# A change to a kernel

A Trainium2 kernel in raw Bass. Each change is traced through the code before it is run; then its result is given, and at the end why.

## The inputs

From the reference program:

~~~python
D_MODEL = 1024
BATCH = 1
SEQ = 256
DEPTH = 1
CTX_LEN = 256
GRID_W = 64
D_RNN = 1024
RNN_HEADS = 4
RNN_HEAD_DIM = D_RNN // RNN_HEADS
CONV_W = 4
LRU_C = 8.0
D_POOL = 1024
POOL_WINDOWS = (2, 4, 8, 16)
POOL_GROUP = D_POOL // len(POOL_WINDOWS)
IN_COLS = 2 * D_RNN + D_POOL + 2 * D_MODEL
N_EXPERTS = 32
TOP_K = 4
D_FF = 1024
SWIGLU_LIMIT = 7.0
SWIGLU_ALPHA = 1.702
EPS = 1e-6
kernel_name = 'hybrid_rglru_pool_moe_block'
_drawn_inputs = setup_inputs
def setup_inputs(seed: int = 0) -> dict:
    key = jax.random.key(seed)
    ks = iter(jax.random.split(key, 40))
    f32 = jnp.float32
    L = DEPTH
    def nrm(shape, scale):
        return jax.random.normal(next(ks), shape, f32) * scale
    def gain(shape):
        return 1.0 + 0.05 * jax.random.normal(next(ks), shape, f32)
    u = jax.random.uniform(next(ks), (L, 2, D_RNN), f32, minval=0.9, maxval=0.999)
    a0 = u ** (1.0 / LRU_C)
    lam = jnp.log(a0) - jnp.log1p(-a0)
    return {
        'x': nrm((BATCH, SEQ, D_MODEL), 1.0),
        'c': nrm((BATCH, D_MODEL), 1.0),
        'ctx': nrm((BATCH, CTX_LEN, D_MODEL), 1.0),
        'c_ctx': nrm((D_MODEL,), 1.0),
        'w_mod': nrm((L, D_MODEL, 6 * D_MODEL), 0.5 * D_MODEL ** -0.5),
        'b_mod': nrm((L, 6 * D_MODEL), 0.02),
        'norm_pre_mix': gain((L, D_MODEL)),
        'norm_post_mix': gain((L, D_MODEL)),
        'norm_pre_ffn': gain((L, D_MODEL)),
        'norm_post_ffn': gain((L, D_MODEL)),
        'w_in': nrm((L, D_MODEL, IN_COLS), D_MODEL ** -0.5),
        'conv_w': nrm((L, CONV_W, D_RNN), CONV_W ** -0.5),
        'conv_b': nrm((L, D_RNN), 0.02),
        'lru_wa': nrm((L, 2, RNN_HEADS, RNN_HEAD_DIM, RNN_HEAD_DIM), RNN_HEAD_DIM ** -0.5),
        'lru_ba': nrm((L, 2, D_RNN), 0.02),
        'lru_wx': nrm((L, 2, RNN_HEADS, RNN_HEAD_DIM, RNN_HEAD_DIM), RNN_HEAD_DIM ** -0.5),
        'lru_bx': nrm((L, 2, D_RNN), 0.02),
        'lru_lambda': lam,
        'pool_w': nrm((L, len(POOL_WINDOWS), POOL_GROUP, POOL_GROUP), POOL_GROUP ** -0.5),
        'pool_scale': 1.0 + 0.1 * jax.random.normal(next(ks), (L, D_POOL), f32),
        'w_rnn_proj': nrm((L, D_RNN, D_MODEL), D_RNN ** -0.5),
        'w_pool_proj': nrm((L, D_POOL, D_MODEL), D_POOL ** -0.5),
        'w_out': nrm((L, D_MODEL, D_MODEL), D_MODEL ** -0.5),
        'router_w': nrm((L, D_MODEL, N_EXPERTS), D_MODEL ** -0.5),
        'router_b': nrm((L, N_EXPERTS), 0.01),
        'exp_w1': nrm((L, N_EXPERTS, D_MODEL, 2 * D_FF), D_MODEL ** -0.5),
        'exp_b1': nrm((L, N_EXPERTS, 2 * D_FF), 0.02),
        'exp_w2': nrm((L, N_EXPERTS, D_FF, D_MODEL), D_FF ** -0.5),
        'exp_b2': nrm((L, N_EXPERTS, D_MODEL), 0.02),
    }
def setup_inputs(seed=0):
    import zlib
    import numpy as np
    out = dict(_drawn_inputs(seed))
    spreads = {}
    factors = {'norm_post_ffn': 4.13, 'lru_ba': 8.0, 'lru_bx': 8.0, 'exp_b1': 8.0, 'exp_b2': 8.0}
    for name, (base, spread) in spreads.items():
        noise = np.random.default_rng([zlib.crc32(name.encode()), seed]).standard_normal(out[name].shape)
        drawn = base * np.exp(spread * noise) if base else spread * noise
        out[name] = __import__('jax').numpy.asarray(drawn.astype(out[name].dtype))
    for name, factor in factors.items():
        out[name] = (out[name] * factor).astype(out[name].dtype)
    return out
~~~

## The kernel

This version passes the check below. Parts that the changes do not touch are left out, as marked.

~~~python
from contextlib import ExitStack
import numpy as np
import concourse.bass as bass
from concourse import mybir
F32 = mybir.dt.float32
I32 = mybir.dt.int32
U32 = mybir.dt.uint32
ALU = mybir.AluOpType
ACT = mybir.ActivationFunctionType
AX = mybir.AxisListType
ds = bass.ds
P = 128
D = 1024
KT = D // P
SEQ = 256
CTX = 256
TOK = CTX + SEQ
TT = SEQ // P
HEADS = 4
ROW = 64
ROWS = SEQ // ROW
PAD = 8
PROW = ROW + 2 * PAD
CONV = 4
E = 32
# ... lines 26 to 32 stand in the diff
NP = E + 1
FIXED = NP - 2
LAST = (E - 2) * CPI
ITEMS = NP + MORE
EPS = 1e-6
LIMIT = 7.0
ALPHA = 1.702
CHUNK = 256
CW = KT * CHUNK
BANK = 512
HALF = 512
# ... lines 44 to 65 left out
def front_plan():
    plan = [("vec", 0, "V")]
    plan += [("xt", k, "VA"[k % 2]) for k in range(KT)]
    plan += [("xr", j, "A") for j in range(4)]
    for s in range(2 * HEADS):
        plan += [("lru", s, None), ("xr", s + 4, "A") if s < 4 else ("xp", s - 4, "A")]
    for kind in ("gg", "mr", "mp"):
        plan += [(kind, c, "A") for c in range(4)]
    plan += [("pw", g, "A") for g in range(4)]
    plan += [("rs", n, "A") for n in range(8)]
# ... lines 76 to 82 stand in the diff
    with ctx:
        def sb(name, shape, dt=F32):
            return ctx.enter_context(nc.sbuf_tensor(name, shape, dt))
        def sem(name):
            return ctx.enter_context(nc.semaphore(name))
        arena = sb("arena", [P, NSLOT * CW])
# ... lines 89 to 94 left out
        RB = sb("RB", [P, 1408])
# ... lines 96 to 98 left out
        psum = [ctx.enter_context(nc.psum_tensor(f"bank{b}", [P, BANK], F32)) for b in range(8)]
        ident = sb("ident", [P, P])
        ones = sb("ones", [P, P])
# ... lines 102 to 110 left out
        sT = sb("sT", [P, 32 * KT])
        small = sb("small", [P, 160])
        lamw = sb("lamw", [P, 8 * 16])
        amod = sb("amod", [P, 2 * KT])
        stat = sb("stat", [P, 32])
        b1r = sb("b1r", [P, HALF])
# ... lines 117 to 122 stand in the diff
        rank = sb("rank", [P, TT * E])
        comb = sb("comb", [P, TT * E])
        xin = arena[:, XC * CW:(XC + 2) * CW].rearrange("p (t d) -> p t d", t=4)
        xc = arena[:, XC * CW:(XC + 2) * CW].rearrange("p (j t) -> p j t", j=KT)
# ... lines 127 to 133 left out
        x1 = x1b[:, :].rearrange("p (t d) -> p t d", t=TT)
        vtok = vtokb[:, :].rearrange("p (t d) -> p t d", t=TT)
        mG = temps[:, 2048:4096].rearrange("p (t d) -> p t d", t=TT)
        vT = temps[:, 0:2048].rearrange("p (j t) -> p j t", j=KT)
        scratch = slot(M2, D)
# ... lines 139 to 141 left out
        row = {"g1": slot(ROWS_AT, D), "sc2": arena[:, ROWS_AT * CW + D:(ROWS_AT + 1) * CW], "sh2": b2buf[:, :], "g2": g2row[:, :]}
# ... lines 143 to 154 left out
        dec = thr
        brow = {g: arena[:, TMP * CW + n * D:TMP * CW + (n + 1) * D] for n, g in enumerate(("g1", "sh2", "sc2", "g2"))}
        nrow = {g: arena[:, TMP * CW + (n + 4) * D:TMP * CW + (n + 5) * D] for n, g in enumerate(("g1", "sc2", "g2"))}
# ... lines 158 to 163 stand in the diff
        ew = RB[:, 96:104].rearrange("p (t k) -> p t k", t=TT)
        mask = RB[:, 128:192].rearrange("p (t e) -> p t e", t=TT)
        oh = RB[:, 192:448].rearrange("p (t k e) -> p t k e", t=TT, k=TOPK)
        ohw = RB[:, 448:704].rearrange("p (t k e) -> p t k e", t=TT, k=TOPK)
        cnt = RB[0:MORE, 704:736]
        ovr = RB[0:MORE, 736:832].rearrange("p (r e) -> p r e", r=3)
# ... lines 170 to 184 left out
        sel = hot[:, 0:128].rearrange("p (t c) -> p t c", t=TT)
        selw = hot[:, 128:384].rearrange("p (t c) -> p t c", t=TT)
        gt = hot[:, 384:640]
        xg = temps[:, 0:512].rearrange("p (h j c) -> p h j c", h=2, j=4)
        xgt = temps[:, 512:1024]
        actT = temps[:, 1024:1536].rearrange("p (h j c) -> p h j c", h=2, j=4)
        yS = temps[:, 1536:2048]
        glu, sg, lin, actf = (temps[:, 2048 + q * HALF:2560 + q * HALF] for q in range(4))
# ... lines 193 to 195 left out
        ring_landed = [sem(f"ring_landed{r}") for r in range(RING)]
        expert_landed = [sem(f"expert_landed{n}") for n in range(WSLOTS)]
        vecs_landed, tokens_landed, late_landed = sem("vecs_landed"), sem("tokens_landed"), sem("late_landed")
        xres_landed, b2_landed = sem("xres_landed"), sem("b2_landed")
        w_used = sem("w_used")
        mod_landed = [sem(f"mod_landed{n}") for n in range(KT)]
        gm_landed = [sem(f"gm_landed{q}") for q in range(4)]
        mod_used, mod_turned, gm_done, uT_act, uT_dve = (
            sem(n) for n in ("mod_used", "mod_turned", "gm_done", "uT_act", "uT_dve"))
        modrow_ready, coef_read, wo_landed, wo_done = (
            sem(n) for n in ("modrow_ready", "coef_read", "wo_landed", "wo_done"))
        mout_ready = sem("mout_ready")
# ... lines 208 to 213 stand in the diff
        consts_ready, pads_ready = sem("consts_ready"), sem("pads_ready")
        job_done = sem("job_done")
        read_act, read_dve = sem("read_act"), sem("read_dve")
        ssq_ready, rstd_var, rstd_root, tok_scaled = sem("ssq_ready"), sem("rstd_var"), sem("rstd_root"), sem("tok_scaled")
        silu_th, silu_ready = sem("silu_th"), sem("silu_ready")
        lam_abs, lam_exp, lru_consts = sem("lam_abs"), sem("lam_exp"), sem("lru_consts")
        mod_ready = sem("mod_ready")
        conv_done = sem("conv_done")
        gates_done, gates_read, coef_ready, lru_done = sem("gates_done"), sem("gates_read"), sem("coef_ready"), sem("lru_done")
        gelu_ready, yrnn_ready, pool_ready = sem("gelu_ready"), sem("yrnn_ready"), sem("pool_ready")
        merged_ready = sem("merged_ready")
        ssq2_ready, var2, root2, x1_ready, v_ready, ssq3_ready, var3, root3 = (
            sem(n) for n in ("ssq2_ready", "var2", "root2", "x1_ready", "v_ready", "ssq3_ready", "var3", "root3"))
        neg_max, exps_ready, mask_ready, comb_ready = (
            sem(n) for n in ("neg_max", "exps_ready", "mask_ready", "comb_ready"))
        table_ready, table_done, items_ready = sem("table_ready"), sem("table_done"), sem("items_ready")
        sel_ready, selw_ready, gather_done = sem("sel_ready"), sem("selw_ready"), sem("gather_done")
        glu_ready, sig_ready, act_ready = sem("glu_ready"), sem("sig_ready"), sem("act_ready")
        spread_done, gt_ready, y_ready, scatter_done = (
            sem(n) for n in ("spread_done", "gt_ready", "y_ready", "scatter_done"))
        ssq4_ready, var4, root4, out_ready = sem("ssq4_ready"), sem("var4"), sem("root4"), sem("out_ready")
        act_warm = sem("act_warm")
        act_chain, dve_chain, pool_chain, tail_chain = sem("act_chain"), sem("dve_chain"), sem("pool_chain"), sem("tail_chain")
        plan = front_plan()
        number, reads = {}, {"A": 0, "V": 0}
        read_at = []
        for kind, n, reader in plan:
# ... lines 241 to 250 left out
        def read_of(kind, n):
            reader, count = read_at[number[kind, n]]
            return (read_act if reader == "A" else read_dve), count
# ... lines 254 to 257 left out
        for kind, n, _ in plan:
# ... lines 259 to 319 left out
        def _(sp):
            def load_expert(q, e, c):
                s = (q * CPI + c) % WSLOTS
                sp.dma_start((w1_at if c < 4 else w2_at)[s], expert_src(e, c)).then_inc(expert_landed[s], 16)
            load_vectors(sp, (ROWS1 + ROWS2)[0::2])
            for k in range(KT):
                sp.dma_start(slot(MOD_SLOTS[k]), w_mod[k * P:(k + 1) * P, 0:CW]).then_inc(mod_landed[k], 16)
            for n, parts in enumerate(chunks):
                if n >= RING:
                    sp.wait_ge(*chunk_used(n - RING))
                else:
                    sp.wait_ge(mod_used, n + 1)
                at = RING_SLOTS[n % RING] * CW
                for src, o in parts:
# ... lines 334 to 339 left out
                    sp.dma_start(dst, src).then_inc(ring_landed[n % RING], 16)
                if n == chunk_no["mr", 3]:
                    sp.wait_ge(lru_done, 2 * HEADS)
                    for g, c in (("g1", 2), ("sh2", 3), ("sc2", 4), ("g2", 5)):
                        sp.dma_start(brow[g], xrows(I["b_mod"][0:1, c * D:(c + 1) * D])).then_inc(brow_landed, 16)
                    for g, name in (("g1", "norm_post_mix"), ("sc2", "norm_pre_ffn"), ("g2", "norm_post_ffn")):
                        sp.dma_start(nrow[g], xrows(I[name])).then_inc(brow_landed, 16)
                if n == chunk_no["pp", 2]:
                    sp.wait_ge(job_done, number["mp", 3] + 1)
                    load_expert(0, 0, 0)
                if n == chunk_no["pp", 3]:
                    sp.wait_ge(job_done, number["pw", 3] + 1)
                    load_expert(0, 0, 1)
                if n == chunk_no["rp", 0]:
                    sp.wait_ge(job_done, number["rs", 7] + 1)
# ... lines 355 to 357 left out
            sp.wait_ge(rows_ready, 1)
            load_expert(0, 0, 2)
            load_expert(0, 0, 3)
            sp.wait_ge(*chunk_used(chunk_no["rp", 1]))
            sp.wait_ge(*chunk_used(chunk_no["rp", 2]))
            load_expert(0, 0, 4)
            sp.wait_ge(*chunk_used(chunk_no["rp", 3]))
            load_expert(0, 0, 5)
            sp.dma_start(x1, I["x"][0].rearrange("(t p) d -> p t d", p=P)).then_inc(xres_landed, 16)
# ... lines 367 to 373 stand in the diff
            for q in range(1, E - 1):
                if q == FETCHED:
                    sp.wait_ge(items_ready, 1)
                e = q if q < FETCHED else sp.value_load(tabE[0:1, q + (q > TWICE):q + (q > TWICE) + 1], min_val=0, max_val=E - 1)
                for c in range(CPI):
                    n = q * CPI + c - WSLOTS
                    if n >= 0:
                        sp.wait_ge(w_used, place_done(n // CPI) * CPI + n % CPI + 1)
                        load_expert(q, e, c)
            last_item = sp.value_load(more[0:1, 0:1], min_val=0, max_val=MORE - 1) + (NP - 1)
            with sp.Fori(NP - 1, last_item + 1) as i:
                e = sp.value_load(tabE[0:1, ds(i, 1)], min_val=0, max_val=E - 1)
                for c in range(CPI):
                    sp.wait_ge(w_used, (i - 1) * CPI + (c + 1))
                    load_expert(E - 2, e, c)
            for t in range(TT):
                for half in range(2):
                    r = slice(half * HALF, (half + 1) * HALF)
                    sp.wait_ge(out_ready, 2 * t + half + 1)
                    sp.dma_start(out[0, t * P:(t + 1) * P, r], x1[:, t, r]).then_inc(out_written, 16)
            sp.wait_ge(out_written, 16 * 2 * TT)
        @block.gpsimd
        def _(pool):
            g = nc.gpsimd
            chain = [0]
            def link(ins):
                chain[0] += 1
                ins.then_inc(pool_chain, 1)
                pool.wait_ge(pool_chain, chain[0])
# ... lines 403 to 426 left out
            for n in range(16):
                k, h, q = n // 2, n % 2, GM_AT[n]
                if n == GM_EARLY:
                    pool.wait_ge(lru_done, 2 * HEADS)
# ... lines 431 to 451 left out
        def _(pe):
            mm = nc.tensor.matmul
            job = [0]
            def start_job(kind, n):
                m = job[0]
                if (kind, n) in TAIL_BANK:
                    if (kind, n) in BANK_AFTER:
                        pe.wait_ge(*read_of(*BANK_AFTER[kind, n]))
# ... lines 460 to 462 left out
                if m >= 4:
                    reader, count = read_at[m - 4]
                    pe.wait_ge(read_act if reader == "A" else read_dve, count)
# ... lines 466 to 482 left out
            def first_bias():
                pe.wait_ge(late_landed, 16 * 6)
                pe.wait_ge(bsel_ready, 1)
                pe.wait_ge(*read_of("vt", 0))
# ... lines 487 to 493 left out
            def bank_read(b):
                pe.wait_ge(*read_of(*max((key for key in number if bank_of(*key) is psum[b]), key=lambda key: number[key])))
# ... lines 496 to 506 left out
            for kind, n, _ in plan:
                if kind == "lru":
# ... lines 509 to 512 left out
                    if n:
                        pe.wait_ge(gates_read, n)
# ... lines 515 to 540 left out
                elif kind == "xr":
                    w = arrive("xr", n - n % 2).rearrange("p (k n) -> p k n", k=KT)
                    j = n % 2
                    for k in range(KT):
                        if n == 0:
                            pe.wait_ge(uT_act if k % 2 else uT_dve, k // 2 + 1)
                        last = mm(b[:, :], w[:, k, j * P:(j + 1) * P], uT[:, k, :], start=(k == 0), stop=(k == KT - 1))
                    end_job(last)
# ... lines 549 to 554 stand in the diff
                    src = {"rp": gT, "pp": ypT}.get(kind, uT[:, :, CTX:TOK])
                    for j in range(2):
                        for k in range(KT):
                            last = mm(b[:, j * SEQ:(j + 1) * SEQ], w[:, k, j * P:(j + 1) * P], src[:, k, :],
# ... lines 559 to 573 left out
                elif kind == "vt":
                    t, q = n // 2, n % 2
                    if n == 0:
                        pe.wait_ge(merged_ready, 4)
                        pe.wait_ge(gates_read, 2 * HEADS)
                        pe.wait_ge(wo_landed, 16 * 4)
# ... lines 580 to 593 stand in the diff
                        wo(1, 1, 2, 6)
# ... lines 595 to 603 stand in the diff
                elif kind == "rk" and n == 0:
                    wo(1, 1, 6, KT)
                    pe.wait_ge(mask_ready, 1)
                    end_job(mm(b[:, 0:E], upper[:, :], mask[:, 0, :], start=True, stop=True))
                elif kind == "rk":
                    fill(b, FILL[2])
                    mm(b[:, 0:E], ones[:, :], mask[:, 0, :], start=True, stop=False)
                    pe.wait_ge(mask_ready, 2)
                    end_job(mm(b[:, 0:E], upper[:, :], mask[:, 1, :], start=False, stop=True))
                    mm(psum[2][:, 0:E], ones[:, :], mask[:, 0, :], start=True, stop=False)
                    mm(psum[2][:, 0:E], ones[:, :], mask[:, 1, :], start=False, stop=True).then_inc(cnt_done, 1)
            def turn_weights():
                pe.wait_ge(comb_ready, 1)
                pe.wait_ge(*read_of("vt", 2))
# ... lines 618 to 639 stand in the diff
                        k = 2 * c + r
                        for q in range(2):
                            for h in range(2):
                                o = q * D + h * HALF
                                last = mm(psum[4 + q][h * SLOTS:(h + 1) * SLOTS, :], xg[:, k // 4, k % 4, :],
                                          w1_at[s][:, r, o:o + HALF], start=False, stop=(k == KT - 1))
                    last.then_inc(w_used, 1)
# ... lines 647 to 671 left out
            def bias_rows():
                pe.wait_ge(ct_read, 1)
                pe.wait_ge(cnt_read, 1)
                pe.wait_ge(b2_landed, 16)
                for t in range(TT):
                    for half in range(2):
                        mm(psum[2 * t + half][:, :], combT[:, t * P:(t + 1) * P], b2s[:, half * 512:(half + 1) * 512],
# ... lines 679 to 689 stand in the diff
                else:
                    scatter(i - 1)
                if first:
                    bank_read(6)
                if not last:
                    gather(i + 1)
# ... lines 696 to 701 left out
                if not last:
                    turn_tokens(i + 1)
                pe.wait_ge(selw_ready, i + 1)
                for t in range(TT):
                    turned = nc.tensor.transpose(psum[5][:, t * P:(t + 1) * P], selw[:, t, :], ident[:, :])
# ... lines 707 to 716 stand in the diff
            last_item = pe.value_load(more[0:1, 0:1], min_val=0, max_val=MORE - 1) + (NP - 1)
            with pe.Fori(FIXED, last_item) as i:
                item(i)
# ... lines 720 to 722 left out
        def _(act):
# ... lines 724 to 726 left out
            def link(ins):
                chain[0] += 1
                ins.then_inc(act_chain, 1)
                act.wait_ge(act_chain, chain[0])
            def job_of(kind, n):
                act.wait_ge(job_done, number[kind, n] + 1)
                return bank_of(kind, n)
            act.wait_ge(read_dve, 1)
            a.activation(small[:, 0:16], vecT[:, 0:16], ACT.Tanh, scale=0.5).then_inc(silu_th, 1)
# ... lines 736 to 743 left out
            a.activation(stat[:, 8:12], stat[:, 4:8], ACT.Sqrt).then_inc(rstd_root, 1)
            for q in range(4):
                act.dma_start(b1r[q * E:(q + 1) * E, :], I["exp_b1"][0][:, q * HALF:(q + 1) * HALF]).then_inc(late_landed, 16)
            act.dma_start(rw[:, :].rearrange("p (k e) -> p k e", k=KT),
                          I["router_w"][0].rearrange("(k p) e -> p k e", p=P)).then_inc(late_landed, 16)
            act.dma_start(rb[:, :], I["router_b"].broadcast_to([P, E])).then_inc(late_landed, 16)
            for k in range(1, KT, 2):
                b = job_of("xt", k)
                a.activation(uT[:, k, :], b[:, :], ACT.Copy).then_inc(read_act, 1)
            act.wait_ge(mod_ready, 1)
            for k in range(1, KT, 2):
                act.wait_ge(read_act, read_at[number["xt", k]][1])
# ... lines 756 to 762 left out
            def take_xr(j):
# ... lines 764 to 766 left out
                a.activation(xrp[:, j % 2, :, 2:2 + CTX], b[:, :].rearrange("p (s t) -> p s t", s=2),
                             ACT.Copy).then_inc(read_act, 1)
# ... lines 769 to 771 left out
            for s in range(2 * HEADS):
# ... lines 773 to 780 left out
                ins.then_inc(gates_read, 1)
                act.wait_ge(gates_read, s + 1)
# ... lines 783 to 792 left out
                else:
# ... lines 794 to 798 left out
                    ins.then_inc(read_act, 1)
            for c in range(4):
                b = job_of("gg", c)
                a.activation(x1b[:, c * 512:(c + 1) * 512], b[:, :], ACT.Copy).then_inc(read_act, 1)
            act.wait_ge(read_act, read_at[number["gg", 3]][1])
            a.activation(x1b[:, :], x1b[:, :], ACT.Gelu_apprx_tanh).then_inc(gelu_ready, 1)
            for kind, dst in (("mr", m1), ("mp", m2)):
                if kind == "mp":
                    act.wait_ge(gm_done, GM_EARLY)
                for c in range(4):
                    b = job_of(kind, c)
                    a.activation(dst[:, c * 512:(c + 1) * 512], b[:, :], ACT.Tanh, scale=0.5).then_inc(read_act, 1)
            for gi in range(4):
# ... lines 812 to 816 left out
                ins.then_inc(read_act, 1)
            for n in range(8):
                b = job_of("rs", n)
                r = row[ACC_ROWS[n // 4][n % 4 // 2]]
# ... lines 821 to 826 stand in the diff
                a.activation(scratch[:, h * HALF:(h + 1) * HALF], psum[2 * t + h][:, :], ACT.Square, scale=0.5,
                             accum_out=small[:, 64 + 2 * t + h:65 + 2 * t + h]).then_inc(ssq2_ready, 1)
                act.wait_ge(ssq2_ready, 2 * t + h + 1)
# ... lines 830 to 845 stand in the diff
            square_mix(1, 0)
            take_turned(0)
            square_mix(1, 1)
            roots(1)
            take_turned(1)
            for t in range(TT):
# ... lines 852 to 863 stand in the diff
                a.activation(sg, glu, ACT.Sigmoid, scale=ALPHA).then_inc(sig_ready, 1)
                if not last:
                    take_tokens(i + 1)
                act.wait_ge(spread_done, i + 1)
                a.activation(gt, psum[5][:, 0:SEQ], ACT.Copy).then_inc(gt_ready, 1)
                if last:
# ... lines 870 to 876 stand in the diff
            last_item = act.value_load(more[0:1, 0:1], min_val=0, max_val=MORE - 1) + (NP - 1)
            with act.Fori(FIXED, last_item) as i:
                item(i)
            item(last_item, last=True)
            def square_out(t, half):
                act.wait_ge(scatter_done, last_item * 2 + (t + 1))
                if half == 0:
                    act.wait_ge(mout_ready, t + 1)
                n = 2 * half + t
                a.activation(glu, psum[2 * t + half][:, :], ACT.Square,
                             accum_out=small[:, 32 + n:33 + n]).then_inc(ssq4_ready, 1)
                act.wait_ge(ssq4_ready, 2 * t + (1 if half else 2))
            def root_out(t):
                act.wait_ge(var4, t + 1)
                a.activation(small[:, 40 + t:41 + t], small[:, 38 + t:39 + t], ACT.Sqrt).then_inc(root4, 1)
# ... lines 892 to 899 stand in the diff
        def _(dve):
            v = nc.vector
            chain = [0]
            def link(ins):
                chain[0] += 1
                ins.then_inc(dve_chain, 1)
                dve.wait_ge(dve_chain, chain[0])
            def job_of(kind, n):
                dve.wait_ge(job_done, number[kind, n] + 1)
                return bank_of(kind, n)
# ... lines 910 to 912 left out
            v.tensor_copy(vecT[:, :], b[:, 0:NVEC]).then_inc(read_dve, 1)
            dve.wait_ge(read_dve, 1)
# ... lines 915 to 926 left out
            v.tensor_scalar(stat[:, 4:8], stat[:, 0:4], 1.0 / D, EPS, ALU.mult, ALU.add).then_inc(rstd_var, 1)
            dve.wait_ge(rstd_root, 1)
            link(v.reciprocal(stat[:, 8:12], stat[:, 8:12]))
            for t in range(4):
                v.tensor_scalar(xin[:, t, :], xin[:, t, :], stat[:, 8 + t:9 + t], None, ALU.mult).then_inc(tok_scaled, 1)
            for k in range(0, KT, 2):
                b = job_of("xt", k)
                v.tensor_copy(uT[:, k, :], b[:, :]).then_inc(read_dve, 1)
# ... lines 935 to 968 left out
            def conv(j):
                dve.wait_ge(read_act, read_at[number["xr", j]][1])
# ... lines 971 to 973 left out
                for w in range(1, CONV):
                    ins = v.scalar_tensor_tensor(o, x[:, :, w:w + CTX], col("conv_w", w * KT + j), o,
# ... lines 976 to 992 left out
            for s in range(2 * HEADS):
# ... lines 994 to 1014 left out
                if d:
                    link(ins)
                    for j in range(2):
                        q = 2 * h + j
                        ins = v.tensor_tensor(hT[:, q, :], hT[:, q, :], hs[:, j, CTX:TOK][:, ::-1], ALU.add)
# ... lines 1020 to 1034 left out
            for gi in range(4):
                dve.wait_ge(read_act, read_at[number["xp", gi]][1])
# ... lines 1037 to 1058 left out
            dve.wait_ge(read_act, read_at[number["rs", 7]][1])
            dve.wait_ge(brow_landed, 16 * 7)
            for g in ("g1", "sh2", "sc2", "g2"):
                ins = v.tensor_tensor(row[g], row[g], brow[g], ALU.add)
            link(ins)
            v.scalar_tensor_tensor(row["g1"], row["g1"], 0.5, nrow["g1"], ALU.mult, ALU.mult)
            v.scalar_tensor_tensor(row["sc2"], row["sc2"], 1.0, nrow["sc2"], ALU.add, ALU.mult)
            v.tensor_tensor(row["g2"], row["g2"], nrow["g2"], ALU.mult).then_inc(rows_ready, 1)
            dve.wait_ge(rows_ready, 1)
            for c in range(4):
                r = slice(c * 512, (c + 1) * 512)
                if c == 0:
# ... lines 1071 to 1082 stand in the diff
                                          ALU.is_equal)
                ins.then_inc(sel_ready, 1)
            def weighted(e, r):
                for t in range(TT):
# ... lines 1087 to 1094 left out
            def tokens_of(t):
                dve.wait_ge(ssq2_ready, 2 * t + 2)
                link(v.tensor_tensor(stat[:, 12 + t:13 + t], small[:, 64 + 2 * t:65 + 2 * t], small[:, 65 + 2 * t:66 + 2 * t], ALU.add))
                v.tensor_scalar(stat[:, 14 + t:15 + t], stat[:, 12 + t:13 + t], 1.0 / D, EPS, ALU.mult, ALU.add).then_inc(var2, 1)
                link(mix_half(t, 1))
# ... lines 1100 to 1120 stand in the diff
                link(v.tensor_copy(ixf[:, t, :], ixu[:, 8 * t:8 * t + 8]))
                xb = ixf[:, t, 0:TOPK].rearrange("p (k e) -> p k e", e=1).broadcast_to([P, TOPK, E])
                link(v.tensor_tensor(oh[:, t], ib, xb, ALU.is_equal))
                v.tensor_reduce(mask[:, t, :], oh[:, t].rearrange("p k e -> p e k"), AX.X, ALU.add).then_inc(mask_ready, 1)
                v.tensor_scalar(stat[:, 28 + t:29 + t], mx[:, t, 0:1], -1.0, None, ALU.mult).then_inc(neg_max, 1)
            def take_rank(t):
                b = job_of("rk", t)
                dve.wait_ge(mask_ready, t + 1)
                ins = v.scalar_tensor_tensor(rank_v[:, t, :], b[:, 0:E], 1.0, mask[:, t, :], ALU.add, ALU.mult)
                ins.then_inc(read_dve, 1)
                dve.wait_ge(*((read_dve, read_at[number["rk", t]][1])))
# ... lines 1132 to 1141 left out
            v.tensor_copy(cnt, psum[2][0:MORE, 0:E]).then_inc(cnt_read, 1)
            dve.wait_ge(exps_ready, TT)
# ... lines 1144 to 1147 left out
            for t in range(TT):
                wb = ew[:, t, :].rearrange("p (k e) -> p k e", e=1).broadcast_to([P, TOPK, E])
                ins = v.tensor_tensor(ohw[:, t], oh[:, t], wb, ALU.mult)
            link(ins)
            v.tensor_reduce(comb_v, ohw.rearrange("p t k e -> p t e k"), AX.X, ALU.add).then_inc(comb_ready, 1)
            dve.wait_ge(comb_ready, 1)
            weighted(0, 0)
            dve.wait_ge(cnt_read, 1)
# ... lines 1156 to 1175 left out
            for r in range(3):
                ins = v.scalar_tensor_tensor(posr[:, r, :], exc, float(r + 1), ovr[:, r, :], ALU.add, ALU.mult)
            link(ins)
            for q, vals in enumerate((ecol, rcol)):
                ins = v.scalar_tensor_tensor(look[:, q, :], posr.rearrange("p r e -> p (r e)"), jcol[0:MORE, 0:1],
                                             vals[0:MORE, :], ALU.is_equal, ALU.mult)
            link(ins)
            v.tensor_reduce(tabf, look, AX.X, ALU.add).then_inc(table_ready, 1)
# ... lines 1184 to 1194 left out
            def item(i, last=False):
                def step(ins, n):
                    ins.then_inc(dve_chain, 1)
                    dve.wait_ge(dve_chain, i * STEPS + (base + n))
                if not last:
                    if isinstance(i, int):
                        e1, r1 = i + 1, int(i == TWICE)
                        if i + 1 >= FETCHED:
                            e1 = dve.value_load(tabE[0:1, i + 1:i + 2], min_val=0, max_val=E - 1)
# ... lines 1204 to 1217 stand in the diff
                if not last:
                    dve.wait_ge(spread_done, i + 1)
                    weighted(e1, r1)
# ... lines 1221 to 1228 left out
            def then(ins):
                tail[0] += 1
                ins.then_inc(tail_chain, 1)
                dve.wait_ge(tail_chain, tail[0])
            def mout_half(t, half):
                if half:
                    dve.wait_ge(ssq4_ready, 2 * t + 1)
                else:
# ... lines 1237 to 1255 stand in the diff
        "exp_w1", "exp_b1", "exp_w2", "exp_b2"]
def kernel(**inputs):
    import concourse.bacc as bacc
# ... lines 1259 to 1269 left out
~~~

## The check

Each version is built for the chip and then run in the instruction-level simulator with its race detector on. The run must end, and the outputs must be finite and agree with the reference within bounds. A version can fail by a data race, a semaphore race, a deadlock, NaN or inf, wrong values, a read of memory that it has not written, or a refusal by the build. The simulator fills memory that was never written with NaN and refuses most reads of bytes that still belong to an earlier tile. The race detector takes semaphore waits and drains, with what follows from them, as order. Queue order serves between TensorE's matmuls and transposes, except in the row-tile case below; on another engine it does not order a compute instruction's write after an earlier compute instruction's read, whatever the distance. It also counts as data races, when nothing orders them, two engines on one PSUM bank and 32-partition quadrant, reads included; two matmuls from different row tiles of one tiling mode into one bank and quadrant; and two Pool instructions in which different Q7 cores both read or both write the same 16 partitions, the cores being counted from each operand's start partition. A wait on an engine's compute instruction covers its earlier compute instructions. Most reads of SBUF or PSUM bytes last written under another tensor's name are refused, padding included.

## Change 1, to the kernel above

~~~diff
--- before.py
+++ after.py
@@ -26,7 +26,7 @@
 TOPK = 4
 SLOTS = 64
 MORE = 16
-FILL = (6, 1, 1)
+FILL = (3, 0, 1)
 CPI = 6
 FETCHED = 2
 TWICE = 15
@@ -76,7 +76,7 @@
     plan += [("pp", c, "V") for c in range(4)]
     plan += [("rp", c, "V") for c in range(4)]
     for t in range(TT):
-        plan += [("vt", 2 * t, "A"), ("vt", 2 * t + 1, "V"), ("lg", t, "V"), ("rk", t, "V")]
+        plan += [("vt", 2 * t, "A"), ("vt", 2 * t + 1, "A"), ("lg", t, "V"), ("rk", t, "V")]
     return plan
 def build(nc, I, out):
     ctx = ExitStack()
@@ -117,6 +117,7 @@
         bsel = sb("bsel", [P, 4 * SLOTS])
         rw = sb("rw", [P, KT * E])
         rb = sb("rb", [P, E])
+        sh2T = sb("sh2T", [P, KT])
         tabE = sb("tabE", [1, ITEMS], I32)
         tabR = sb("tabR", [1, ITEMS], I32)
         more = sb("more", [1, 1], I32)
@@ -158,6 +159,8 @@
         wpair = [arena[:, n * CW:(n + 2) * CW] for n in PAIRS]
         w1_at = [w.rearrange("p (r n) -> p r n", r=2) for w in wpair]
         w2_at = [w.rearrange("p (r n) -> p r n", r=4) for w in wpair]
+        sh2rw = RB[:, 0:KT * E].rearrange("p (k e) -> p k e", k=KT)
+        sh2sum = RB[:, KT * E:KT * E + E]
         lg = RB[:, 0:64].rearrange("p (t e) -> p t e", t=TT)
         mx = RB[:, 64:80].rearrange("p (t k) -> p t k", t=TT)
         ixf = RB[:, 80:96].rearrange("p (t k) -> p t k", t=TT)
@@ -208,6 +211,8 @@
         cnt_done, cnt_read = sem("cnt_done"), sem("cnt_read")
         ct_done, ct_read = sem("ct_done"), sem("ct_read")
         brow_landed, rows_ready = sem("brow_landed"), sem("rows_ready")
+        sh2_turned, sh2_ready, rb_summed, w_ready, gather_half = (
+            sem(n) for n in ("sh2_turned", "sh2_ready", "rb_summed", "w_ready", "gather_half"))
         bsel_ready, xgt_ready, xT_done, xg_ready = sem("bsel_ready"), sem("xgt_ready"), sem("xT_done"), sem("xg_ready")
         actT_done, actT_ready = sem("actT_done"), sem("actT_ready")
         out_written = sem("out_written")
@@ -367,7 +372,7 @@
             sp.wait_ge(wo_done, 2 * TT)
             load_expert(1, 1, 0)
             load_expert(1, 1, 1)
-            sp.wait_ge(ssq3_ready, TT)
+            sp.wait_ge(ssq3_ready, 2 * TT)
             sp.wait_ge(v_ready, TT)
             load_expert(1, 1, 2)
             sp.dma_start(b2s, I["exp_b2"][0]).then_inc(b2_landed, 16)
@@ -549,6 +554,10 @@
                 elif kind in ("xp", "gg", "mr", "mp", "rp", "pp"):
                     if kind == "rp" and n == 0:
                         pe.wait_ge(yrnn_ready, 1)
+                    if kind == "rp" and n == 3:
+                        pe.wait_ge(gates_read, 2 * HEADS)
+                        pe.wait_ge(sh2_ready, 1)
+                        mm(psum[3][:, 0:E], ones[:, :], sh2sum, start=True, stop=True).then_inc(rb_summed, 1)
                     if kind == "pp" and n == 0:
                         pe.wait_ge(read_act, read_at[number["pw", 3]][1])
                     w = arrive(kind, n).rearrange("p (k n) -> p k n", k=KT)
@@ -580,14 +589,15 @@
                         wo(0, 0)
                         wo(0, 1)
                         wo(1, 0)
+                        pe.wait_ge(rb_summed, 2)
                         wo(1, 1, 0, 2)
                     if n == 2:
                         first_bias()
                         fill(psum[0], FILL[0])
-                    pe.wait_ge(v_ready, t + 1)
+                    pe.wait_ge(w_ready, 2 * t + q + 1)
                     for j in range(4):
                         k = 4 * q + j
-                        last = nc.tensor.transpose(b[:, j * P:(j + 1) * P], vtok[:, t, k * P:(k + 1) * P], ident[:, :])
+                        last = nc.tensor.transpose(b[:, j * P:(j + 1) * P], mG[:, t, k * P:(k + 1) * P], ident[:, :])
                     end_job(last)
                 elif kind == "lg":
                     if n == 0:
@@ -595,9 +605,9 @@
                         pe.wait_ge(late_landed, 16 * 6)
                     if n == 1:
                         fill(b, FILL[1])
-                    pe.wait_ge(read_act, read_at[number["vt", 2 * n]][1])
-                    pe.wait_ge(read_dve, read_at[number["vt", 2 * n + 1]][1])
                     for k in range(KT):
+                        if k % 4 == 0:
+                            pe.wait_ge(*read_of("vt", 2 * n + k // 4))
                         last = mm(b[:, 0:E], vT[:, k, n * P:(n + 1) * P], rw[:, k * E:(k + 1) * E],
                                   start=(k == 0), stop=(k == KT - 1))
                     end_job(last)
@@ -618,22 +628,44 @@
                 for t in range(TT):
                     last = nc.tensor.transpose(psum[0][0:E, t * P:(t + 1) * P], comb_v[:, t, :], ident[:, :])
                 last.then_inc(ct_done, 1)
+            def first_gather():
+                pe.wait_ge(v_ready, TT)
+                pe.wait_ge(sel_ready, 1)
+                for q in range(2):
+                    r = slice(q * 256, (q + 1) * 256)
+                    if q:
+                        pe.wait_ge(cnt_read, 1)
+                    for t in range(TT):
+                        for h in range(2):
+                            last = mm(psum[3 - q][h * SLOTS:(h + 1) * SLOTS, r], sel[:, t, :],
+                                      vtok[:, t, h * HALF + q * 256:h * HALF + (q + 1) * 256], start=(t == 0), stop=(t == TT - 1))
+                    last.then_inc(gather_half, 1)
+            def first_turn(q):
+                pe.wait_ge(xgt_ready, q + 1)
+                if q:
+                    bank_read(7)
+                for j in range(2 * q, 2 * q + 2):
+                    last = nc.tensor.transpose(psum[1 + 6 * q][:, j * P:(j + 1) * P], xgt[:, q * 256 + j % 2:q * 256 + 256:2], ident[:, :])
+                last.then_inc(xT_done, 1)
             def gather(n):
                 pe.wait_ge(sel_ready, n + 1)
-                b = psum[3] if isinstance(n, int) and n == 0 else psum[6]
+                b = psum[6]
                 for t in range(TT):
                     for h in range(2):
                         last = mm(b[h * SLOTS:(h + 1) * SLOTS, :], sel[:, t, :], vtok[:, t, h * HALF:(h + 1) * HALF],
                                   start=(t == 0), stop=(t == TT - 1))
                 last.then_inc(gather_done, 1)
             def turn_tokens(n):
-                pe.wait_ge(xgt_ready, n + 1)
-                b = psum[1] if isinstance(n, int) and n == 0 else psum[4]
+                pe.wait_ge(xgt_ready, n + 2)
+                b = psum[4]
                 for j in range(4):
                     last = nc.tensor.transpose(b[:, j * P:(j + 1) * P], xgt[:, j // 2 * 256 + j % 2:j // 2 * 256 + 256:2], ident[:, :])
                 last.then_inc(xT_done, 1)
-            def first_map(i):
+            def first_map(i, first=False):
                 for c in range(4):
+                    if first and c == 1:
+                        turn_weights()
+                        pe.wait_ge(xg_ready, 2)
                     s = slot_of(i, c)
                     pe.wait_ge(expert_landed[s], landed_at(i, c))
                     for r in range(2):
@@ -679,11 +711,11 @@
                            start=True, stop=False, skip_group_check=True)
             def item(i, first=False, last=False):
                 pe.wait_ge(bsel_ready, i + 1)
-                pe.wait_ge(xg_ready, i + 1)
+                pe.wait_ge(xg_ready, 1 if first else i + 2)
                 if not first:
                     pe.wait_ge(gt_ready, i)
                     bias_products()
-                first_map(i)
+                first_map(i, first)
                 if first:
                     turn_table()
                     bias_rows()
@@ -707,10 +739,10 @@
                 turned.then_inc(spread_done, 1)
                 pe.wait_ge(actT_ready, i + 1)
                 second_map(i)
-            gather(0)
+            first_gather()
             pe.wait_ge(*read_of("vt", 3))
-            turn_tokens(0)
-            turn_weights()
+            first_turn(0)
+            first_turn(1)
             item(0, first=True)
             for i in range(1, FIXED):
                 item(i)
@@ -821,6 +853,9 @@
                 a.activation(r[:, n % 2 * HALF:(n % 2 + 1) * HALF], b[:, :], ACT.Copy).then_inc(read_act, 1)
             a.activation(stat[:, 16:18], ones[:, 0:2], ACT.Sqrt).then_inc(act_warm, 1)
             act.wait_ge(act_warm, 1)
+            act.wait_ge(rows_ready, 1)
+            for kk in range(KT):
+                act.dma_start(sh2T[:, kk:kk + 1], row["sh2"][0:1, kk * P:(kk + 1) * P]).then_inc(sh2_turned, 16)
             act.wait_ge(merged_ready, 4)
             def square_mix(t, h):
                 act.wait_ge(wo_done, 2 * t + h + 1)
@@ -830,16 +865,19 @@
             def roots(t):
                 act.wait_ge(var2, t + 1)
                 a.activation(stat[:, 16 + t:17 + t], stat[:, 14 + t:15 + t], ACT.Sqrt).then_inc(root2, 1)
-                act.wait_ge(x1_ready, t + 1)
-                a.activation(scratch[:, :], x1[:, t, :], ACT.Square,
-                             accum_out=stat[:, 20 + t:21 + t]).then_inc(ssq3_ready, 1)
-                act.wait_ge(ssq3_ready, t + 1)
+                for h in range(2):
+                    n = 2 * t + h
+                    act.wait_ge(x1_ready, n + 1)
+                    a.activation(scratch[:, h * HALF:(h + 1) * HALF], x1[:, t, h * HALF:(h + 1) * HALF], ACT.Square,
+                                 accum_out=small[:, 68 + n:69 + n]).then_inc(ssq3_ready, 1)
+                    act.wait_ge(ssq3_ready, n + 1)
                 act.wait_ge(var3, t + 1)
                 a.activation(stat[:, 24 + t:25 + t], stat[:, 22 + t:23 + t], ACT.Sqrt).then_inc(root3, 1)
             def take_turned(t):
-                b = job_of("vt", 2 * t)
-                a.activation(vT[:, 0:4, t * P:(t + 1) * P], b[:, :].rearrange("p (j t) -> p j t", j=4),
-                             ACT.Copy).then_inc(read_act, 1)
+                for q in range(2):
+                    b = job_of("vt", 2 * t + q)
+                    a.activation(vT[:, 4 * q:4 * q + 4, t * P:(t + 1) * P], b[:, :].rearrange("p (j t) -> p j t", j=4),
+                                 ACT.Copy).then_inc(read_act, 1)
             square_mix(0, 0)
             square_mix(0, 1)
             roots(0)
@@ -852,12 +890,21 @@
                 act.wait_ge(neg_max, t + 1)
                 a.activation(ew[:, t, :], mx[:, t, 0:TOPK], ACT.Exp, bias=stat[:, 28 + t:29 + t],
                              accum_out=stat[:, 30 + t:31 + t]).then_inc(exps_ready, 1)
+            def take_first():
+                for q in range(2):
+                    r = slice(q * 256, (q + 1) * 256)
+                    act.wait_ge(gather_half, q + 1)
+                    a.activation(xgt[:, r], psum[3 - q][:, r], ACT.Copy).then_inc(xgt_ready, 1)
+                for q in range(2):
+                    act.wait_ge(xT_done, q + 1)
+                    a.activation(xg[:, :, 2 * q:2 * q + 2, :], psum[1 + 6 * q][:, q * 256:(q + 1) * 256].rearrange(
+                        "p (j h c) -> p h j c", j=2, h=2), ACT.Copy).then_inc(xg_ready, 1)
             def take_tokens(n):
-                act.wait_ge(gather_done, n + 1)
-                b = psum[3] if isinstance(n, int) and n == 0 else psum[6]
+                act.wait_ge(gather_done, n)
+                b = psum[6]
                 a.activation(xgt, b[:, :], ACT.Copy).then_inc(xgt_ready, 1)
-                act.wait_ge(xT_done, n + 1)
-                b = psum[1] if isinstance(n, int) and n == 0 else psum[4]
+                act.wait_ge(xT_done, n + 2)
+                b = psum[4]
                 a.activation(xg, b[:, :].rearrange("p (j h c) -> p h j c", j=4, h=2), ACT.Copy).then_inc(xg_ready, 1)
             def item(i, last=False):
                 act.wait_ge(glu_ready, i + 1)
@@ -870,7 +917,7 @@
                     a.activation(small[:, 40:42], ones[:, 0:2], ACT.Sqrt).then_inc(act_warm, 1)
                 act.wait_ge(w_used, i * CPI + CPI)
                 a.activation(yS, psum[6][:, :], ACT.Copy).then_inc(y_ready, 1)
-            take_tokens(0)
+            take_first()
             for i in range(FIXED):
                 item(i)
             act.wait_ge(items_ready, 1)
@@ -892,8 +939,8 @@
             act.wait_ge(act_warm, 2)
             square_out(0, 1)
             square_out(0, 0)
+            root_out(0)
             square_out(1, 1)
-            root_out(0)
             square_out(1, 0)
             root_out(1)
         @block.vector
@@ -1071,12 +1118,19 @@
                     dve.wait_ge(read_act, read_at[number["mp", 3]][1])
                 b = job_of("pp", c)
                 v.scalar_tensor_tensor(m2[:, r], m2[:, r], 1.0, b[:, :], ALU.add, ALU.mult).then_inc(read_dve, 1)
+            dve.wait_ge(sh2_turned, 16 * KT)
+            dve.wait_ge(late_landed, 16 * 6)
+            sh = sh2T[:, :].rearrange("p (k e) -> p k e", e=1).broadcast_to([P, KT, E])
+            link(v.tensor_tensor(sh2rw, rw[:, :].rearrange("p (k e) -> p k e", k=KT), sh, ALU.mult))
+            v.tensor_reduce(sh2sum, sh2rw.rearrange("p k e -> p e k"), AX.X, ALU.add).then_inc(sh2_ready, 1)
             for c in range(4):
                 r = slice(c * 512, (c + 1) * 512)
                 b = job_of("rp", c)
                 v.scalar_tensor_tensor(m1[:, r], m1[:, r], 1.0, b[:, :], ALU.add, ALU.mult).then_inc(read_dve, 1)
                 dve.wait_ge(read_dve, read_at[number["rp", c]][1])
                 v.tensor_tensor(m1[:, r], m1[:, r], m2[:, r], ALU.add).then_inc(merged_ready, 1)
+            dve.wait_ge(rb_summed, 1)
+            v.tensor_tensor(rb[:, :], rb[:, :], psum[3][:, 0:E], ALU.add).then_inc(rb_summed, 1)
             def one_hot(e, r):
                 for t in range(TT):
                     ins = v.tensor_scalar(sel[:, t, :], slotno[:, ds(r * 128, SLOTS)], rank[:, ds(e + t * E, 1)], None,
@@ -1100,21 +1154,29 @@
                 dve.wait_ge(root2, t + 1)
                 link(v.reciprocal(stat[:, 18 + t:19 + t], stat[:, 16 + t:17 + t]))
                 dve.wait_ge(xres_landed, 16)
-                v.scalar_tensor_tensor(x1[:, t, :], mG[:, t, :], stat[:, 18 + t:19 + t], x1[:, t, :],
-                                       ALU.mult, ALU.add).then_inc(x1_ready, 1)
-                dve.wait_ge(x1_ready, t + 1)
-                link(v.tensor_tensor(vtok[:, t, :], x1[:, t, :], row["sc2"], ALU.mult))
-                dve.wait_ge(ssq3_ready, t + 1)
-                v.tensor_scalar(stat[:, 22 + t:23 + t], stat[:, 20 + t:21 + t], 1.0 / D, EPS, ALU.mult, ALU.add).then_inc(var3, 1)
+                for h in range(2):
+                    r = slice(h * HALF, (h + 1) * HALF)
+                    v.scalar_tensor_tensor(x1[:, t, r], mG[:, t, r], stat[:, 18 + t:19 + t], x1[:, t, r],
+                                           ALU.mult, ALU.add).then_inc(x1_ready, 1)
+                for h in range(2):
+                    r = slice(h * HALF, (h + 1) * HALF)
+                    dve.wait_ge(x1_ready, 2 * t + h + 1)
+                    if h:
+                        dve.wait_ge(ssq3_ready, 2 * t + 2)
+                        s0, s1 = (small[:, 68 + 2 * t + q:69 + 2 * t + q] for q in range(2))
+                        link(v.tensor_tensor(stat[:, 20 + t:21 + t], s0, s1, ALU.add))
+                        v.tensor_scalar(stat[:, 22 + t:23 + t], stat[:, 20 + t:21 + t], 1.0 / D, EPS, ALU.mult, ALU.add).then_inc(var3, 1)
+                    v.tensor_tensor(mG[:, t, r], x1[:, t, r], row["sc2"][:, r], ALU.mult).then_inc(w_ready, 1)
                 dve.wait_ge(root3, t + 1)
                 link(v.reciprocal(stat[:, 26 + t:27 + t], stat[:, 24 + t:25 + t]))
-                v.scalar_tensor_tensor(vtok[:, t, :], vtok[:, t, :], stat[:, 26 + t:27 + t], row["sh2"],
+                dve.wait_ge(w_ready, 2 * t + 2)
+                v.scalar_tensor_tensor(vtok[:, t, :], mG[:, t, :], stat[:, 26 + t:27 + t], row["sh2"],
                                        ALU.mult, ALU.add).then_inc(v_ready, 1)
             def route(t):
-                b = job_of("vt", 2 * t + 1)
-                v.tensor_copy(vT[:, 4:8, t * P:(t + 1) * P], b[:, :].rearrange("p (j t) -> p j t", j=4)).then_inc(read_dve, 1)
                 b = job_of("lg", t)
-                v.tensor_tensor(lg[:, t, :], b[:, 0:E], rb[:, :], ALU.add).then_inc(read_dve, 1)
+                dve.wait_ge(rb_summed, 2)
+                v.scalar_tensor_tensor(lg[:, t, :], b[:, 0:E], stat[:, 26 + t:27 + t], rb[:, :],
+                                       ALU.mult, ALU.add).then_inc(read_dve, 1)
                 dve.wait_ge(read_dve, read_at[number["lg", t]][1])
                 link(v.max(mx[:, t, :], lg[:, t, :]))
                 link(v.max_index(ixu[:, 8 * t:8 * t + 8], mx[:, t, :], lg[:, t, :]))
@@ -1204,14 +1266,17 @@
                     else:
                         e1 = dve.value_load(tabE[0:1, ds(i + 1, 1)], min_val=0, max_val=E - 1)
                         r1 = dve.value_load(tabR[0:1, ds(i + 1, 1)], min_val=0, max_val=3)
-                    dve.wait_ge(gather_done, i + 1)
+                    if isinstance(i, int) and i == 0:
+                        dve.wait_ge(gather_half, 2)
+                    else:
+                        dve.wait_ge(gather_done, i)
                     one_hot(e1, r1)
                 dve.wait_ge(w_used, i * CPI + 4)
                 v.tensor_scalar(glu, psum[4][:, :], LIMIT, None, ALU.min).then_inc(glu_ready, 1)
+                step(v.tensor_scalar(lin, psum[5][:, :], LIMIT, -LIMIT, ALU.min, ALU.max), 1)
                 dve.wait_ge(glu_ready, i + 1)
                 dve.wait_ge(sig_ready, i + 1)
-                step(v.tensor_tensor(sg, glu, sg, ALU.mult), 1)
-                step(v.tensor_scalar(lin, psum[5][:, :], LIMIT, -LIMIT, ALU.min, ALU.max), 2)
+                step(v.tensor_tensor(sg, glu, sg, ALU.mult), 2)
                 v.scalar_tensor_tensor(actf, lin, 1.0, sg, ALU.add, ALU.mult).then_inc(act_ready, 1)
                 dve.wait_ge(actT_done, i + 1)
                 v.tensor_copy(actT, psum[7][:, :].rearrange("p (j h c) -> p h j c", j=4, h=2)).then_inc(actT_ready, 1)
@@ -1237,19 +1302,26 @@
                     dve.wait_ge(scatter_done, last_item * 2 + (t + 1))
                 r = slice(half * HALF, (half + 1) * HALF)
                 return v.tensor_tensor(mout[:, t, r], psum[2 * t + half][:, :], row["g2"][:, r], ALU.mult)
-            for t in range(TT):
-                mout_half(t, 0).then_inc(mout_ready, 1)
-                then(mout_half(t, 1))
+            def variance(t):
                 dve.wait_ge(ssq4_ready, 2 * t + 2)
                 then(v.tensor_tensor(small[:, 36 + t:37 + t], small[:, 32 + t:33 + t], small[:, 34 + t:35 + t], ALU.add))
                 v.tensor_scalar(small[:, 38 + t:39 + t], small[:, 36 + t:37 + t], 1.0 / D, EPS, ALU.mult, ALU.add).then_inc(var4, 1)
+            def output(t):
                 dve.wait_ge(root4, t + 1)
                 then(v.reciprocal(small[:, 42 + t:43 + t], small[:, 40 + t:41 + t]))
-                dve.wait_ge(mout_ready, t + 1)
                 for half in range(2):
                     r = slice(half * HALF, (half + 1) * HALF)
                     v.scalar_tensor_tensor(x1[:, t, r], mout[:, t, r], small[:, 42 + t:43 + t], x1[:, t, r],
                                            ALU.mult, ALU.add).then_inc(out_ready, 1)
+            mout_half(0, 0).then_inc(mout_ready, 1)
+            then(mout_half(0, 1))
+            variance(0)
+            mout_half(1, 0).then_inc(mout_ready, 1)
+            then(mout_half(1, 1))
+            dve.wait_ge(mout_ready, TT)
+            output(0)
+            variance(1)
+            output(1)
 _INS = ["x", "c", "ctx", "c_ctx", "w_mod", "b_mod", "norm_pre_mix", "norm_post_mix", "norm_pre_ffn",
         "norm_post_ffn", "w_in", "conv_w", "conv_b", "lru_wa", "lru_ba", "lru_wx", "lru_bx", "lru_lambda",
         "pool_w", "pool_scale", "w_rnn_proj", "w_pool_proj", "w_out", "router_w", "router_b",
~~~

### Trace

1. Hunks in order.
- `FILL` becomes (3, 0, 1).
- Odd `vt` jobs move to reader "A".
- New `sh2T` [P, 8]. New views `sh2rw` RB[0:256] and `sh2sum` RB[256:288]. Five new semaphores.
- SP waits `ssq3_ready` for 4 instead of 2.
- PE: a matmul into psum[3] at rp 3, `rb_summed` before wo(1,1), transposes from `mG` on `w_ready`, `lg` waits per half.
- PE: `first_gather` (psum[3], psum[2]), `first_turn` (psum[1], psum[7]), shifted counts, `turn_weights` moved inside `first_map`.
- ACT: eight DMAs into `sh2T`, squares of x1 by halves into small[68:72], `take_turned` over two jobs, `take_first`, tail order.
- DVE: sh2·rw products, `rb` update, tokens by halves, logits scaled after the matmul, `lin` before `sg`, tail pipelined.

2. Algebra of the router. Before: v = x1·sc2·rstd + sh2, logits v@rw + rb. Now `vT` holds w = x1·sc2, and `scalar_tensor_tensor(lg, b, stat[26+t], rb, mult, add)` gives rstd·(w@rw) + rb'. rb' = rb + `ones`ᵀ@`sh2sum`, where sh2sum[p,e] = Σk rw[p,k,e]·sh2T[p,k]. rw is loaded as "(k p) e -> p k e", and sh2T[:,kk] comes from sh2[kk·128+p]. The indices agree, and the values are equal up to rounding.

3. `sh2T` DMAs. ACT waits `rows_ready` 1, so `row["sh2"]` is written. Eight increments of 16 go to one semaphore, and DVE waits 16·KT = 128, the full sum, so no early subset can pass it. Source [1,128] and destination [128,1] have equal counts, and both take the partition from dim 0, as the Trainium skill's DMA rules require. Whether the builder accepts differing shapes is not printed. The later `b2s` load waits `v_ready` 2, which DVE reaches only after `sh2_turned` 128. This closes.

4. RB reuse. `sh2rw` is read by the reduce, and `lg` RB[0:64] is written later by DVE. DVE waits `rb_summed` 1 in between. PE raised it after waiting `sh2_ready` 1, which covers the reduce's read. `oh` RB[192:448] overwrites `sh2sum`, read by that same matmul, so the same wait covers it. Earlier uses of RB stand in left-out lines.

5. psum[3] at rp 3: could another job hold it? PE waits `gates_read` 8, the same wait that precedes wo into psum[2t+h], so the gates used the low banks. DVE reads it after `rb_summed` 1 and increments to 2. wo(1,1), the next writer, waits 2. The two increments are ordered by DVE's wait, so this is no semaphore race. DVE makes `sh2_ready` before it takes rp 0, and ACT issues the DMAs before waiting `merged_ready`. There is no cycle.

6. tokens_of(0). x1 halves raise `x1_ready` to 1 and 2. w half 0 overwrites mG[:,0,0:512], read by the first x1 instruction, and waits `x1_ready` 1. Half 1 waits 2. ACT squares with `x1_ready` n+1 and reaches `ssq3_ready` 2. DVE waits 2t+2 = 2, sums, gives `var3`; then w half 1, `root3`, reciprocal, `w_ready` 2, and vtok. For t=1 the values are 3, 4 and `ssq3_ready` 4. ACT's scratch halves each follow a wait on the prior increment. SP's wait of 4 matches the last square.

7. `vt` jobs and a possible cycle. ACT order: roots(0), square_mix(1,0), take_turned(0) needing vt 0 and vt 1, square_mix(1,1) needing `wo_done` 4. PE finishes wo(1,0) before vt 0, and vt 1 needs `w_ready` 2, which needs `ssq3_ready` 2 from roots(0), already past. The end of wo(1,1) sits at rk 0, after lg 0, which needs vt 1 read by ACT; ACT reads it before square_mix(1,1). No cycle. lg waits `read_of("vt", 2n)` at k=0 and 2n+1 at k=4, matching vT halves 0:4 and 4:8. `read_at` counts follow ACT's order vt 0, 1, 2, 3.

8. Fill of psum[0] and `cnt` into psum[2]. The old `pe.wait_ge(v_ready, t + 1)` of the `vt` jobs went. PE now holds `w_ready` 2 before vt 2, and 4 before rk 1. The w instructions follow the DVE mix reads, and through root2 and ssq2 the ACT squares. Closed. FILL[1] = 0 is a question for the body of `fill`, which is left out.

9. first_gather. q=0 writes psum[3] columns 0:256; q=1 writes psum[2] columns 256:512 after `cnt_read` 1. ACT reads the other bank meanwhile. The h groups occupy partitions 0:64 and 64:128, different quadrants, so their `start` flags do not clear each other (the Trainium skill's PSUM page: clearing is per bank and quadrant). xgt receives the same layout as before.

10. first_turn. q=0: psum[1] columns 0:256 after `read_of("vt",3)` and `xgt_ready` 1. q=1: psum[7] columns 256:512 after `xgt_ready` 2 and `bank_read(7)`. ACT writes xg j 0:2, then 2:4. first_map c=0 uses k=0,1 (j 0,1) under `xg_ready` 1; c=1 uses k=2,3 under `xg_ready` 2. Exactly matched. Later PE writes to psum[7] follow `xg_ready` 2.

11. turn_weights at c=1 waits `comb_ready`, which needs `exps_ready` 2. ACT gives those before `take_first`. DVE's copy of `combT` is in left-out lines, but c=0 needs nothing from it, and no ACT line before `take_first` waits `ct_done`. `bias_rows` still comes after. No cycle shows.

12. Counts. After the first item's loads: xgt 2, xT 2, xg 2, gather_done 0. n=1: gather_done 1, ACT waits n=1; xgt 3 = n+2; xT 3 = n+2; xg 3 = i+2 for i=1. Middle i=10: take_tokens(11) waits gather_done 11; xgt 13, xT 13; item 11 waits xg 13. DVE in item 0 waits `gather_half` 2 before rewriting sel, and in item 10 waits gather_done 10, the gather that read sel. The loop variable gives the same formulas; the last item loads nothing. xg's overwrite for n=1 waits xT_done 3, behind first_map(0) on PE.

13. `lin` earlier: could it overwrite lin while the previous `actf` reads it? DVE waited `actT_done` of the previous item, behind `act_ready`. In item 0 its bytes overlap mG of t=1; `w_used` 4 follows PE's `v_ready` 2 wait. psum[5] is complete at `w_used` i·6+4. The steps are still 1 and 2 in order, so STEPS holds.

14. Tail. DVE: mout(0,0) → `mout_ready` 1; mout(0,1) after ssq4 1; variance(0) after ssq4 2 → var4 1; mout(1,0) → `mout_ready` 2; mout(1,1) after ssq4 3. ACT: root_out(0) on var4 1, then square (1,1) → 3, (1,0) after `mout_ready` 2 → 4. No wait points backwards. Bank pairs at any time: DVE psum[1] with ACT psum[0]; DVE psum[2] with ACT psum[3]. output(0) waits root4 1, and mout is covered by `then` and `mout_ready` 2. `out_ready` still rises in SP's order.

15. Each suspicion closes on printed lines. What remains open is the unseen use of small[68:72], earlier uses of RB, `fill` with 0, and the shapes of the sh2T DMA. The riskiest new access is the split xg and its banks psum[1] and psum[7], closed by `pe.wait_ge(xg_ready, 2)` at c=1 and `bank_read(7)`. The forecast is a pass.

Verdict before the run: it passes the check (chance of passing: 77 in 100).

### Result

The version passed the check. It also gave the right result on a Trainium2 chip.

## Why change 1 passed

A near version failed with a data race:

~~~text
PsumBankConflict: PSUM bank conflict (core 0): Activation READ(bank3) and the earlier PE WRITE(bank3) both use PSUM bank 3, partitions 0-31, and nothing orders them: the earlier instruction is PE instruction #691 and engine Activation is only synchronized with PE instructions through #688.
Prior Instruction I-3004 :  PE Matmult out=[dt.float32@bank3_set+256:[[512, 64], [1, 256]]] in=[dt.float32@vtokb_set+1280:[[2048, 128], [1, 256]], dt.float32@hot_set+64:[[640, 128], [1, 64]]] start_tensor_calc=False stop_tensor_calc=True tile_size=(128, 64) tile_position=(0, 0) 
[cut]
~~~

From that version to this one:

~~~diff
--- before.py
+++ after.py
@@ -634,13 +634,17 @@
                 for q in range(2):
                     r = slice(q * 256, (q + 1) * 256)
+                    if q:
+                        pe.wait_ge(cnt_read, 1)
                     for t in range(TT):
                         for h in range(2):
-                            last = mm(psum[3][h * SLOTS:(h + 1) * SLOTS, r], sel[:, t, :],
+                            last = mm(psum[3 - q][h * SLOTS:(h + 1) * SLOTS, r], sel[:, t, :],
                                       vtok[:, t, h * HALF + q * 256:h * HALF + (q + 1) * 256], start=(t == 0), stop=(t == TT - 1))
                     last.then_inc(gather_half, 1)
             def first_turn(q):
                 pe.wait_ge(xgt_ready, q + 1)
+                if q:
+                    bank_read(7)
                 for j in range(2 * q, 2 * q + 2):
-                    last = nc.tensor.transpose(psum[1][:, j * P:(j + 1) * P], xgt[:, q * 256 + j % 2:q * 256 + 256:2], ident[:, :])
+                    last = nc.tensor.transpose(psum[1 + 6 * q][:, j * P:(j + 1) * P], xgt[:, q * 256 + j % 2:q * 256 + 256:2], ident[:, :])
                 last.then_inc(xT_done, 1)
             def gather(n):
@@ -891,8 +895,8 @@
                     r = slice(q * 256, (q + 1) * 256)
                     act.wait_ge(gather_half, q + 1)
-                    a.activation(xgt[:, r], psum[3][:, r], ACT.Copy).then_inc(xgt_ready, 1)
+                    a.activation(xgt[:, r], psum[3 - q][:, r], ACT.Copy).then_inc(xgt_ready, 1)
                 for q in range(2):
                     act.wait_ge(xT_done, q + 1)
-                    a.activation(xg[:, :, 2 * q:2 * q + 2, :], psum[1][:, q * 256:(q + 1) * 256].rearrange(
+                    a.activation(xg[:, :, 2 * q:2 * q + 2, :], psum[1 + 6 * q][:, q * 256:(q + 1) * 256].rearrange(
                         "p (j h c) -> p h j c", j=2, h=2), ACT.Copy).then_inc(xg_ready, 1)
             def take_tokens(n):
~~~

The riskiest place is the halved first gather. PE writes the second half while ACT copies the first, and ACT has waited only for `gather_half` 1.

The near version put both halves in `psum[3]`. Its message names a write at `bank3_set+256`, with `vtokb_set+1280` (t=1, h=0, q=1) and `hot_set+64` (`sel` of t=1). That is PE #691, the third of four matmuls in the second half. ACT was ordered only through #688, which fits the last matmul of the first half. The reader is likely the q=0 copy of `psum[3][:, r]`. Disjoint columns do not help: the message gives the bank-and-partition rule, and the Trainium skill's PSUM page says the same for bank × 32-partition quadrant.

Here `psum[3 - q]` sends the second half to bank 2. `pe.wait_ge(cnt_read, 1)` orders it after DVE's `v.tensor_copy(cnt, psum[2][0:MORE, 0:E])`.

The transposes had the same shape in `psum[1]`: PE could write j=2, 3 while ACT read the first 256 columns. Now `psum[1 + 6 * q]` uses bank 7 for the second pair, after `bank_read(7)`. The near run stopped at bank 3, so a conflict in bank 1 was not run.

The trace in hindsight. The forecast was right. Step 9 decided it: q=0 in `psum[3]`, q=1 in `psum[2]` after `cnt_read` 1, with ACT reading the other bank. Step 10 did the same for `psum[1]` and `psum[7]`. No step's conclusion is false, but the list of bank pairs in step 14 is incomplete: DVE on `psum[0]` with ACT on `psum[1]`, and DVE on `psum[3]` with ACT on `psum[2]`, can also occur, and these too are different banks.

Step 5 inferred which banks the gates use. Steps 4, 8 and 11 left earlier RB use, the body of `fill` and the `combT` copy unseen. The result settles these for the check, together with the use of `small[68:72]` and whether the builder takes the `sh2T` DMA shapes. The right result on the chip supports them in that run.

To carry over. When one gather or transpose is split so that ACT reads the first half while PE writes the second, check that the halves use different PSUM banks or different 32-partition quadrants, and that each newly borrowed bank has a wait on its last reader.
